# A change to a kernel

A Trainium2 kernel in raw Bass. Each change is traced through the code before it is run; then its result is given, and at the end why.

## The inputs

From the reference program:

~~~python
D_MODEL = 1024
BATCH = 1
SEQ = 256
DEPTH = 1
SSM_EXPAND = 2
SSM_D_INNER = SSM_EXPAND * D_MODEL
SSM_HEAD_DIM = 64
SSM_HEADS = SSM_D_INNER // SSM_HEAD_DIM
SSM_GROUPS = 4
SSM_HPG = SSM_HEADS // SSM_GROUPS
SSM_STATE = 128
SSM_CONV = 4
SSM_CHUNK = 128
SSM_CONV_DIM = SSM_D_INNER + 2 * SSM_GROUPS * SSM_STATE
NSA_HEADS = 16
NSA_HEAD_DIM = 64
NSA_WIDTH = NSA_HEADS * NSA_HEAD_DIM
NSA_KV_GROUPS = 2
NSA_HPG = NSA_HEADS // NSA_KV_GROUPS
NSA_KV_WIDTH = NSA_KV_GROUPS * NSA_HEAD_DIM
CMP_BLOCK = 32
CMP_STRIDE = 16
CMP_HIDDEN = 256
SEL_BLOCK = 64
SEL_TOPK = 4
WINDOW = 512
NSA_QBLOCK = 64
ROPE_THETA = 10000.0
MOE_GROUPS = 4
EXPERTS_PER_GROUP = 8
N_EXPERTS = MOE_GROUPS * EXPERTS_PER_GROUP
EXPERT_TOPK = 2
EXPERT_HIDDEN = 256
NORM_EPS = 1e-6
IN_SIZES = (SSM_D_INNER, SSM_CONV_DIM, SSM_HEADS, NSA_WIDTH, NSA_KV_WIDTH, NSA_KV_WIDTH, NSA_KV_WIDTH, NSA_KV_WIDTH, NSA_KV_WIDTH, NSA_KV_WIDTH, 3 * NSA_HEADS, D_MODEL, D_MODEL)
DEPTH_2 = 2
GRID_W = 64
def setup_inputs(seed=0):
    out = dict(first_inputs(seed))
    for name, value in second_inputs(seed + 1).items():
        if name != "x":
            out[name + "_2"] = value
    return out
def setup_inputs(seed=0):
    import zlib
    import numpy as np
    out = dict(_drawn_inputs(seed))
    spreads = {}
    factors = {'cmp_pe_k': 8.0,
     'cmp_pe_v': 8.0,
     'b_router_group': 5.32,
     'b_router_expert': 4.677,
     'norm1_g_2': 8.0,
     'norm2_g_2': 6.491,
     'ffn_conv_b_2': 7.038,
     'gqa_q_norm_g_2': 8.0,
     'gqa_k_norm_g_2': 8.0,
     'mla_q_norm_g_2': 8.0,
     'mla_kv_norm_g_2': 8.0,
     'final_norm_g_2': 2.785}
    for name, (base, spread) in spreads.items():
        noise = np.random.default_rng([zlib.crc32(name.encode()), seed]).standard_normal(out[name].shape)
        drawn = base * np.exp(spread * noise) if base else spread * noise
        out[name] = jnp.asarray(drawn.astype(out[name].dtype))
    for name, factor in factors.items():
        out[name] = (out[name] * factor).astype(out[name].dtype)
    return out
~~~

## The kernel

This version passes the check below. Parts that the changes do not touch are left out, as marked.

~~~python
import math
from contextlib import ExitStack
import numpy as np
import concourse.bass as bass
from concourse import mybir
F32 = mybir.dt.float32
I32 = mybir.dt.int32
ACT = mybir.ActivationFunctionType
ALU = mybir.AluOpType
AX = mybir.AxisListType
ds = bass.ds
P = 128
# ... lines 13 to 37 left out
FFN = 2816
FB = FFN // P
_sizes = (DIN, CONV_DIM, HEADS, NH * DH) + (NKV * DH,) * 6 + (3 * NH, D, D)
O_Z, O_XBC, O_DT, O_Q, O_KC, O_VC, O_KS, O_VS, O_KW, O_VW, O_GN, O_GS, O_GA = (
    sum(_sizes[:i]) for i in range(len(_sizes)))
SLOTW = 4096
NSLOT = 6
# ... lines 45 to 64 left out
STREAMS = {
# ... lines 66 to 68 left out
    "ada2": (24, 4096), "gqav": (1, 2048), "gqa": (4, 3072), "gqao": (4, 2048), "up": (2 * FB, 2048), "down": (16, FB * P),
# ... lines 70 to 76 left out
class Pair:
    def __init__(self, scores=None, values=None, tiles=(), branches=1, w=0, gate=None, output=None):
        self.scores, self.values, self.tiles = scores, values, tiles
        self.branches, self.w, self.gate, self.output = branches, w, gate, output
# ... lines 81 to 137 left out
def build(nc, dr):
    with ExitStack() as ctx:
# ... lines 140 to 143 left out
        banks = ctx.enter_context(nc.psum_tensor("bank", [P, 8, 512], F32))
        bank = [banks[:, i, :] for i in range(8)]
# ... lines 146 to 168 left out
        def slot(s, w=SLOTW):
            return ring[:, s * SLOTW:s * SLOTW + w]
# ... lines 171 to 174 left out
        class Place:
            def __init__(self, buf, at=0):
                self.buf, self.at = buf, at
            def __call__(self, *shape):
                n = int(np.prod(shape))
                ap = self.buf[:, self.at:self.at + n]
                self.at += n
                assert self.at <= self.buf.shape[1]
# ... lines 183 to 190 left out
        slot_landed = [sem(f"slot{i}_landed") for i in range(NSLOT)]
        slot_free = [sem(f"slot{i}_free") for i in range(NSLOT)]
        gqa_landed = [sem(f"gqa{i}_landed") for i in range(KVG)]
        gu_landed = [sem(f"gate_up{i}_landed") for i in range(2)]
        dn_landed = [sem(f"down{i}_landed") for i in range(4)]
# ... lines 196 to 198 left out
        names = """
# ... lines 200 to 212 left out
            ffn_mm ffn_acc ffn_taps ffn_silu ffn_ev stored""".split()
# ... lines 214 to 225 left out
        after_merged = pl.at
# ... lines 227 to 263 left out
        assert pl.at <= 10752
# ... lines 265 to 272 left out
        assert pl.at <= 4200
# ... lines 274 to 286 left out
        sel_a, sel_b, selm, pos = (pl(2, NE) for _ in range(4))
        cnt = pl(2)
        firsts, after, limit, spread = pl(2), pl(1), pl(1), pl(1)
        reached, passed, offset, table = pl(OVER), pl(OVER), pl(OVER), pl(2 * OVER)
        start = pl(NE)
        offset_i, over_offset_i, over_expert_i = pl(NE), pl(OVER), pl(OVER)
        pick, wpick, wpick_b = pl(2, NPOS), pl(2, NPOS), pl(NPOS)
        s_t = pl(PT, T)
        hsil, he, he_t = pl(2, P), pl(2, P), pl(2, P)
        assert pl.at <= 2 * SLOTW
        pl = Place(arena)
        o2 = pl(KD, T2)
        o2x = arena[:, 0:KD * T].rearrange("p (k t) -> p k t", k=KD)
        gqa_all = pl(KD, T2)
        gka = pl(KVG, T2)
        gva = pl(4, KVG * DH)
        gq_cos, gq_sin = pl(T), pl(T)
        pl = Place(arena)
        gq_sq, gq_std = pl(3, 512), pl(3, 512)
        pl = Place(arena, KD * T)
        mqa = pl(2 * KD, T)
        cqn = pl(3, T)
        ckvn = pl(2, T2)
        mka = [hn, pl(KD, T2)]
        pl = Place(ring[:, SLOTW:2 * SLOTW])
        mva = pl(4, 2 * KD * ND)
        pl = Place(spare, 4200)
        kr_raw, kr_roped = pl(512), pl(512)
        qcos, qsin = pl(T), pl(T)
        assert pl.at <= 2 * SLOTW
        pl = Place(spare)
        mq_raw = [pl(2, T) for _ in range(2)]
        mq_t, mq_tmp = pl(2, T), pl(2, T)
        cq_sq, ckv_sq = Place(spare)(3, T), Place(spare, 3 * T)(2, T2)
        act = Place(arena)(FB, T2)
        ffn_acc = Place(spare)(4, T2)
        def gqa_block(b, g):
            block = gqa_all[:, ds(g * 2 + b, 1), :] if b < 2 else gka[:, ds(g, 1), :]
# ... lines 325 to 330 stand in the diff
            return not isinstance(i, int) or i < end
        block = ctx.enter_context(nc.Block())
        @block.sync
        def _(sp):
# ... lines 335 to 340 stand in the diff
                        sp.wait_ge(slot_free[sl], i * per[sl] + (used[sl] + before + 1))
                        sp.dma_start(slot(sl, STREAMS[name][1]), dr[name][bass.ts(chunk(i), P), :]) \
                            .then_inc(slot_landed[sl], 16)
                if trips > 1:
                    with sp.Fori(0, trips) as i:
                        body(i)
                else:
                    body(0)
                for _, sl, _ in plan:
                    used[sl] += trips
            sp.dma_start(consts[:, :], dr["consts"]).then_inc(setup_landed, 16)
            for v in range(VT):
                r = min(P, VR - v * P)
                sp.dma_start(vec_rows[0:r, v, :], dr["vecs"][v * P:v * P + r, :]).then_inc(setup_landed, 16)
            sp.dma_start(pos_i.bitcast(I32), dr["positions"]).then_inc(setup_landed, 16)
            sp.dma_start(resid[:, :, 0:T], dr["xt"].rearrange("p (k t) -> p k t", k=KD)).then_inc(setup_landed, 16)
            def c4(q):
                return lambda i: i * 4 + q
            def c2(q):
                return lambda i: i * 2 + q
            def c1(i):
                return i
            def at(n):
                return lambda i: n + i
            stream(1, [("ada", q, at(q)) for q in range(4)])
            sp.dma_start(rows32[:, 0:2 * HEADS], dr["ssm_rows"]).then_inc(rest_landed, 16)
            sp.dma_start(rows32[:, 3 * HEADS:], dr["route_rows"]).then_inc(rest_landed, 16)
            sp.dma_start(w_small, dr["w_small"].rearrange("p (k n) -> p k n", k=KD)).then_inc(rest_landed, 16)
            sp.dma_start(c_row, dr["c_rows"][:, 0:D]).then_inc(rest_landed, 16)
            sp.dma_start(c_rows[:, :, :], dr["c_rows"][:, D:3 * D].rearrange("p (v d) -> p v d", v=2)).then_inc(rest_landed, 16)
            sp.dma_start(w_route[:, :, :], dr["w_route"].rearrange("p (k n) -> p k n", k=KD)).then_inc(rest_landed, 16)
            sp.dma_start(w_cmp2[:, :, :], dr["w_cmp2"].rearrange("p (k n) -> p k n", k=2)).then_inc(rest_landed, 16)
            sp.dma_start(resid[:, :, T:T2], dr["ctxt"].rearrange("p (k t) -> p k t", k=KD)).then_inc(rest_landed, 16)
            stream(1, [("x", 1, at(0)), ("bc", 2, at(0))])
            stream(GRP - 1, [("x", 1, at(1)), ("adat", 3, c2(0)), ("bc", 2, at(1)), ("z", 0, c1), ("adat", 3, c2(1))])
            stream(1, [("adat", 3, at(6)), ("z", 0, at(GRP - 1)), ("adat", 3, at(7))])
            stream(1, [("wso", 2, at(0)), ("gs", 3, at(0)), ("wso", 0, at(1)), ("gs", 5, at(1)), ("ada2", 1, at(0)),
                       ("ada2", 4, at(1)), ("wso", 2, at(2)), ("gs", 3, at(2)), ("ada2", 1, at(2)), ("wso", 0, at(3)),
                       ("gs", 5, at(3)), ("ada2", 4, at(3))])
            stream(1, [("cw1", 1, at(0)), ("kv", 2, at(0)), ("kv", 3, at(1)), ("ada2", 4, at(4)), ("ada2", 5, at(5)),
                       ("cw1", 0, at(1)), ("ada2", 4, at(6)), ("ada2", 5, at(7))])
            stream(4, [("q", 2, c1)])
            stream(1, [("nga", 1, at(0)), ("ada2", 0, at(8)), ("ada2", 3, at(9)), ("nga", 2, at(1)), ("nga", 1, at(2)),
                       ("ada2", 0, at(10)), ("nga", 2, at(3)), ("ada2", 3, at(11))])
            stream(2, [("wo", 3, c2(0)), ("wo", 0, c2(1))])
            def load_gate_up(i, e):
                sp.dma_start(slot(i % 2), dr["egu"][bass.ts(e, P), :]).then_inc(gu_landed[i % 2], 16)
            def load_down(i, e):
                sp.dma_start(w_down(i % 4), dr["edn"][bass.ts(e, P), :]).then_inc(dn_landed[i % 4], 16)
            sp.wait_ge(slot_free[1], used[1] + 1)
            load_gate_up(1, 1)
            sp.wait_ge(slot_free[2], used[2] + 1)
            for i in range(2):
                load_down(i, i)
            sp.wait_ge(slot_free[3], used[3] + 1)
            for i in range(2, 4):
                load_down(i, i)
            sp.wait_ge(slot_free[0], used[0] + 1)
            load_gate_up(0, 0)
            sp.wait_ge(phase, 3 * (MOE_PHASE - 1))
            sp.dma_start(iota, dr["iota"]).then_inc(s["moe_iota"], 16)
            expert = list(range(NE))
            for i in range(2, ITEMS):
                if i == NE:
                    sp.wait_ge(s["route_dve"], 6)
                if i >= NE:
                    expert.append(sp.value_load(over_expert_i.bitcast(I32)[0:1, i - NE:i - NE + 1], min_val=0, max_val=NE - 1))
                sp.wait_ge(s["moe_h"], i - 1)
                load_gate_up(i, expert[i])
                if i >= 4:
                    sp.wait_ge(s["moe_y"], i - 3)
                    load_down(i, expert[i])
            sp.wait_ge(over_landed, 32 * ITEMS)
            sp.dma_start(ys, rows_dram[0:NPOS, :].rearrange("(j p) d -> p j d", p=P)).then_inc(s["moe_back"], 16)
            sp.wait_ge(phase, 3 * MOE_PHASE)
# ... lines 416 to 442 stand in the diff
                    for sl in (1, 2, 3):
                        sp.wait_ge(slot_free[sl], used[sl] + 1)
                    for g in range(KVG):
                        sp.dma_start(w_gqa(g), dr["gqa"][bass.ts(g, P), :]).then_inc(gqa_landed[g], 16)
                    sp.wait_ge(s["q_mm"], 4 + 3 * KVG)
                    stream(2, [("gqao", 1, c2(0)), ("gqao", 2, c2(1))])
                else:
# ... lines 450 to 457 stand in the diff
        @block.tensor
        def _(pe):
            used = [0] * NSLOT
            n = counts()
            ended = [0]
            mm, tr = nc.tensor.matmul, nc.tensor.transpose
            for sl in range(4):
                pe.sem_inc(slot_free[sl], 1)
            def end_phase():
                pe.drain().then_inc(phase, 1)
                ended[0] += 1
                pe.wait_ge(phase, 3 * ended[0])
            def landed(sl, i=0):
                pe.wait_ge(slot_landed[sl], (i + used[sl] + 1) * 16)
            def free(*slots):
                for sl in slots:
                    pe.drain().then_inc(slot_free[sl], 1)
            def taken(trips, *slots):
                for sl in slots:
                    used[sl] += trips
            def dot(out, lhs, rhs, k):
                for i in range(k):
                    last = mm(out, lhs(i), rhs(i), start=i == 0, stop=i == k - 1)
                return last
            def ada_rows(b, sl, count):
                pe.wait_ge(slot_landed[sl], count * 16)
                for k in range(KD):
                    o = 32 * (k % 4)
                    last = mm(bank[b][o:o + 32, :], csil[:, k, :], slot(sl)[:, k * 512:(k + 1) * 512],
                              start=k < 4, stop=k >= 4)
                last.then_inc(s["ada_mm"], 1)
                free(sl)
            def ada_cols(out, c, buf, ncol):
                pe.wait_ge(s["ada_rows"], c + 1)
                for x in range(4):
                    last = mm(out[:, 2 * x:2 * x + ncol], row_buf[:, buf, x * P:(x + 1) * P], C("fold")[:, 0:ncol],
                              start=True, stop=True)
                last.then_inc(s["ada_cols"], 1)
# ... lines 496 to 509 left out
            def gemm(trips, slots, per, kb, rhs, w):
                q4 = len(slots) * per
                with pe.Fori(0, trips) as i:
                    for c, sl in enumerate(slots):
                        landed(sl, i)
                        for b in range(per):
                            m = c * per + b
                            pe.wait_ge(s["gemm_ev"], i * q4 + (n["gemm_mm"] + m + 1))
                            last = dot(bank[m % 4][:, 0:w],
                                       lambda k: slot(sl)[:, (k * per + b) * P:(k * per + b + 1) * P],
                                       lambda k: rhs(k), kb)
                            last.then_inc(s["gemm_mm"], 1)
                        free(sl)
                taken(trips, *slots)
                n["gemm_mm"] += trips * q4
            def gated_out(pairs, kb, rhs, gate_at):
                with pe.Fori(0, 2) as i:
                    for c, (sl, gsl) in enumerate(pairs):
# ... lines 528 to 530 left out
                        for b in range(2):
                            m = c * 2 + b
                            pe.wait_ge(s["out_ev"], i * 4 + (n["out_mm"] + m + 1))
                            dot(bank[m][:, 0:T], lambda k: slot(sl)[:, (k * 2 + b) * P:(k * 2 + b + 1) * P], rhs, kb)
                            last = dot(bank[m][:, T:T2],
                                       lambda k: slot(gsl)[:, gate_at + (k * 2 + b) * P:gate_at + (k * 2 + b + 1) * P],
# ... lines 537 to 539 left out
                for sl, gsl in pairs:
                    taken(2, *{sl, gsl})
                n["out_mm"] += 8
            def attention(pairs, per, done, outs):
                N = len(pairs)
                for p in range(N + 3):
# ... lines 546 to 550 left out
                    if 2 <= p < N + 2:
# ... lines 552 to 555 left out
                        for e in range(2):
                            for x, c in enumerate(pairs[t].tiles):
# ... lines 558 to 579 left out
            taken(1, 0, 1, 2, 3)
# ... lines 581 to 586 left out
            def project(b, sl, width, first):
                for x in range(2):
                    last = dot(bank[b][:, x * T:(x + 1) * T],
                               lambda k: slot(sl)[:, k * width + (first + x) * P:k * width + (first + x + 1) * P], hx, KD)
# ... lines 591 to 692 left out
            taken(GRP, 0, 1, 2)
            pe.wait_ge(s["ssm_sq"], GRP)
            squares()
            taken(2 * GRP, 3)
            end_phase()
            for sl in (4, 5):
                pe.sem_inc(slot_free[sl], 1)
            gated_out([(2, 3), (0, 5)], DIN // P, lambda k: ynorm[:, k, :], 0)
            taken(2, 1, 4)
            end_phase()
            def kvw(sl, x):
                return lambda k: slot(sl)[:, k * 384 + x * P:k * 384 + (x + 1) * P]
# ... lines 705 to 727 left out
            for x in range(2):
                landed(1 - x)
                for hb in range(2):
                    o = (x * 2 + hb) * 2 * NCMP
                    last = dot(bank[7][:, o:o + 2 * NCMP],
                               lambda k: slot(1 - x)[:, k * HID + hb * P:k * HID + hb * P + P],
# ... lines 734 to 736 left out
            taken(1, 0, 1, 2, 3)
            taken(2, 4, 5)
# ... lines 739 to 754 left out
            def queries(j):
# ... lines 756 to 758 left out
                for u in range(2):
                    last = dot(bank[0][:, u * T:(u + 1) * T], lambda k: slot(2)[:, (2 * k + u) * P:(2 * k + u + 1) * P], hx, KD)
# ... lines 761 to 767 left out
                for t, (u, half, qt) in enumerate(order):
# ... lines 769 to 777 left out
            taken(4, 2)
# ... lines 779 to 806 left out
            taken(2, 0, 3)
            end_phase()
            gemm(2, (3, 0), 2, KD, lambda k: merged[:, k, :], T)
# ... lines 810 to 843 left out
            def step(i):
                if i < ITEMS:
# ... lines 846 to 850 left out
                    for k in range(KD):
                        for q in range(2):
                            last = mm(bank[x][64 * q:64 * q + 64, 0:T], x_t[x][:, k, :], slot(x)[:, k * 512 + q * T:k * 512 + (q + 1) * T],
# ... lines 854 to 890 left out
            for l in range(2):
                norm(T2)
                if l == 0:
                    landed(0)
                    for t in range(4):
                        last = dot(bank[6 + t // 2][:, (t % 2) * T:(t % 2 + 1) * T], lambda k: hn_block(k)[:, t * P:(t + 1) * P],
                                   lambda k: slot(0)[:, k * T:(k + 1) * T], KD)
                    last.then_inc(s["v_mm"], 1)
                    free(0)
                    taken(1, 0)
# ... lines 901 to 945 left out
                    gemm(2, (1, 2), 2, KD, lambda k: o2[:, k, :], T2)
                else:
                    landed(0)
                    for b in range(3):
                        last = dot(bank[1 + b][:, 0:T], lambda k: slot(0)[:, k * 384 + b * P:k * 384 + (b + 1) * P],
                                   lambda k: hn_block(k)[:, 0:T], KD)
                    landed(1)
                    for b in range(2):
                        dot(bank[4 + b][:, :], lambda k: slot(1)[:, k * 288 + b * P:k * 288 + (b + 1) * P],
                            lambda k: hn[:, k, :], KD)
                    dot(bank[6][ND:QK, :], lambda k: slot(1)[:, k * 288 + 256:k * 288 + 288], lambda k: hn[:, k, :], KD) \
                        .then_inc(s["kv_mm"], 1)
                    free(0, 1)
                    taken(1, 0, 1)
# ... lines 960 to 966 left out
                    def heads(it, q, trip):
                        if upto(it, 8):
                            sl = 2 + q
                            landed(sl, trip)
                            uq = slot(sl)[:, 0:576].rearrange("p (k h c) -> p k h c", k=3, h=2)
                            ukv = slot(sl)[:, 576:1088].rearrange("p (k h c) -> p k h c", k=2, h=2)
# ... lines 973 to 986 left out
                            x = 1 - q
                            pe.wait_ge(s["q_raw"], it + 4)
                            mm(bank[4 * x][0:QK, :], C("pmla", QK), mq_raw[x][0:QK], start=True, stop=True).then_inc(s["q_rot"], 1)
                    for q in range(2):
                        heads(q, q, 0)
                    with pe.Fori(1, 4) as trip:
                        for q in range(2):
                            heads(trip * 2 + q, q, trip)
                    heads(8, 0, 4)
                    taken(4, 2, 3)
                    end_phase()
                    def mla_pair(it, qt):
                        def scores(*out):
                            for e in range(2):
                                last = mm(out[e], mqa[0:QK, 2 * it + e, qt * P:(qt + 1) * P], mla_keys(slice(0, QK), it // 2, it % 2, e),
                                          start=True, stop=True)
                            return last
                        def values(out, pt):
                            for k in range(4):
                                for e in range(2):
                                    last = mm(out[64 * e:64 * e + 64, qt * P:(qt + 1) * P],
                                              mva[:, k, it * P + e * 64:it * P + (e + 1) * 64], pt[:, e, k * P:(k + 1) * P],
                                              start=k == 0, stop=k == 3)
                            return last
                        return Pair(scores, values, tiles=[k * P for k in range(4)])
                    pe.wait_ge(s["cmp_ready"], 2)
                    attention([mla_pair(it, t) for it in range(8) for t in range(2)], 2, 48, 16)
                    end_phase()
                    gemm(2, (0, 2), 2, KD, lambda k: o2x[:, k, :], T)
                w = T2 if l == 0 else T
                norm(w)
                with pe.Fori(0, FB // 2) as i:
                    for q in range(2):
                        landed(2 + q, i)
                        pe.wait_ge(s["ffn_ev"], i * 2 + (n["ffn_ev"] + q + 1))
                        for x in range(2):
                            dot(bank[2 * q + x][:, 0:w], lambda k: slot(2 + q)[:, (2 * k + x) * P:(2 * k + x + 1) * P],
# ... lines 1024 to 1032 stand in the diff
                    return act[:, k, 0:w]
                gemm(2, (0, 1, 2, 3), 1, FB, act_block, w)
            norm(T)
            normed()
            end_phase()
        @block.scalar
        def _(act_e):
            n = counts()
            norms = [0]
            ended = [0]
            fn = nc.scalar.activation
            def end_phase():
                act_e.drain().then_inc(phase, 1)
                ended[0] += 1
                act_e.wait_ge(phase, 3 * ended[0])
            def sums(w, updated):
                b = norms[0]
                for k in range(KD):
                    if updated:
                        act_e.wait_ge(s["gemm_ev"], n["gemm_ev"] + 4 + k + 1)
                    fn(hn[:, k, 0:w], resid[:, k, 0:w], ACT.Square).then_inc(s["sq_ready"], 1)
                n["gemm_ev"] += KD * updated
                act_e.wait_ge(s["ss_ready"], b + 1)
                fn(rstd[:, 0:w], bank[7][:, 0:w], ACT.Sqrt, scale=1.0 / D, bias=C("eps")).then_inc(s["std_ready"], 1)
                norms[0] += 1
            def shifted(w, shift, layer):
                for k in range(KD):
                    act_e.wait_ge(s["hn_scaled"], n["hn_scaled"] + k + 1)
                    for part in range(w // T):
                        x = hn[:, k, part * T:(part + 1) * T]
                        last = fn(x, x, ACT.Identity, bias=ada[layer][:, shift + k, part:part + 1])
                    last.then_inc(s["hn_ready"], 1)
                n["hn_scaled"] += KD
            def norm(w, shift=None, layer=0, updated=True):
                sums(w, updated)
                if shift is not None:
                    shifted(w, shift, layer)
            def gated_out():
# ... lines 1071 to 1261 left out
            for l in range(2):
# ... lines 1263 to 1321 left out
                cw, cb = VO["ffn_conv_w_2"] + l * 3 * 2 * FB, VO["ffn_conv_b_2"] + l * 2 * FB
                with act_e.Fori(0, FB // 2) as i:
                    for q in range(2):
                        j = i * 2 + q
                        act_e.wait_ge(s["ffn_ev"], j + (n["ffn_ev"] + 1))
                        for x in range(2):
                            act_e.wait_ge(s["ffn_mm"], j * 2 + (2 * n["ffn_ev"] + x + 1))
                            fn(ffn_acc[:, 2 * q + x, 0:w], bank[2 * q + x][:, 0:w], ACT.Identity,
                               scale=cols[:, ds(j + (cw + 2 * FB + x * FB), 1)], bias=cols[:, ds(j + (cb + x * FB), 1)]) \
                                .then_inc(s["ffn_acc"], 1)
                        act_e.wait_ge(s["ffn_taps"], j + (n["ffn_ev"] + 1))
                        g = ffn_acc[:, 2 * q + 1, 0:w]
                        fn(g, g, ACT.Silu).then_inc(s["ffn_silu"], 1)
                n["ffn_ev"] += FB
# ... lines 1336 to 1363 left out
        def _(ve):
# ... lines 1365 to 1370 left out
            ve.sem_inc(s["ffn_ev"], 2)
# ... lines 1372 to 1378 left out
            def ada_bias(layer, src, chunks, first, ncol, bias):
                src = src.rearrange("p (n c) -> p n c", c=2)[:, :, 0:ncol]
                V.tensor_tensor(ada[layer][:, ds(first * 4, chunks * 4), 0:ncol], src,
# ... lines 1382 to 1384 left out
            def ada_turned(sl, landings, layer, first, x, blocks, frees, spare_banks=None):
                if landings is not None:
                    ve.wait_ge(slot_landed[sl], landings)
                ncol = 1 if layer == 0 else 2
                for b in blocks:
                    w = slot(sl)[:, b * D:(b + 1) * D]
                    for v in range(ncol):
                        if v < ncol - 1:
                            products = banks[:, spare_banks:spare_banks + 2, :].rearrange("p b n -> p (b n)")
                        else:
                            products = w
                        V.scalar_tensor_tensor(products, w, 1.0,
                                               c_row if layer == 0 else c_rows[:, v, :], ALU.mult, ALU.mult,
                                               accum_out=sums[x][:, b, v:v + 1])
                    if ncol > 1 and b < blocks[-1]:
                        ve.drain()
                ve.drain().then_inc(slot_free[sl], 1) if frees else ve.drain()
                m, lo = len(blocks), blocks[0]
                bias = VO["b_ada"] if layer == 0 else VO["ada_b_2"] + 48 * (layer - 1)
                V.tensor_tensor(ada[layer][:, ds(first + lo, m), 0:ncol], sums[x][:, lo:lo + m, 0:ncol],
                                cols[:, ds(first + (lo + bias), m)].unsqueeze(2).to_broadcast([P, m, ncol]), ALU.add)
            def modulate(layer, which, ncol, gain):
                for part in range(ncol):
                    V.scalar_tensor_tensor(mod[layer][:, which, part, :], ada[layer][:, 8 + 24 * which:16 + 24 * which, part], 1.0,
                                           cols[:, gain:gain + KD], ALU.add, ALU.mult)
                ve.drain()
            def norm(w, gain, out, shifted):
                ve.wait_ge(s["std_ready"], norms[0] + 1)
                V.reciprocal(rstd[:, 0:w], rstd[:, 0:w])
                ve.drain()
                for k in range(KD):
                    for part in range(w // T):
                        a, b = part * T, (part + 1) * T
                        last = V.scalar_tensor_tensor(out[:, k, a:b], resid[:, k, a:b], gain(part)[:, k:k + 1],
                                                      rstd[:, a:b], ALU.mult, ALU.mult)
                    last.then_inc(s["hn_scaled"] if shifted else s["hn_ready"], 1)
                norms[0] += 1
            def gated_out(first, ada_slots, taken, chunk):
                with ve.Fori(0, 2) as i:
                    for m in range(4):
                        sl = ada_slots[m // 2]
                        ada_turned(sl, i * 16 + 16 * (taken[m // 2] + 1) if m % 2 == 0 else None, 1, i * 8 + (chunk + m // 2) * 4,
                                   m // 2, range(2) if m % 2 == 0 else range(2, 4), m % 2 == 1, 6)
                        ve.wait_ge(s["out_sig"], i * 4 + (n["out_mm"] + m + 1))
                        dst = merged[:, ds(i * 4 + m, 1), :].rearrange("p a t -> p (a t)")
                        if first:
                            V.tensor_tensor(dst, bank[m][:, 0:T], out_sig[:, m, :], ALU.mult).then_inc(s["out_ev"], 1)
                        else:
                            V.tensor_tensor(out_tmp[:, m % 2, :], bank[m][:, 0:T], out_sig[:, m, :], ALU.mult)
# ... lines 1434 to 1442 stand in the diff
                            dst = resid[:, ds(i * per_trip + m, 1), a:b].rearrange("p a t -> p (a t)")
                            last = V.scalar_tensor_tensor(
                                dst, bank[m % 4][:, a:b],
                                ada[layer][:, ds(i * per_trip + (gate + m), 1), part:part + 1].rearrange("p a t -> p (a t)"),
                                dst, ALU.mult, ALU.add)
                        last.then_inc(s["gemm_ev"], 1)
                n["gemm_mm"] += trips * per_trip
            def attention(pairs, per, done, output):
                N = len(pairs)
                for p in range(N + 4):
                    if p < N:
                        u = pairs[p]
                        x = 2 * (p % 2)
                        ve.wait_ge(s["att_S"], done + p + 1)
                        V.tensor_reduce(nmax[p % 3][:, :, 0:u.branches],
                                        banks[:, x:x + 2, 0:u.branches * u.w].rearrange("p e (b k) -> p e b k", b=u.branches),
                                        AX.X, ALU.max, negate=True).then_inc(s["att_max"], 1)
                    if 1 <= p < N + 1:
                        t = p - 1
                        u = pairs[t]
                        ve.wait_ge(s["att_exp"], 2 * (done + t + 1))
                        fac = pfac[t % 3][:, :, 0:u.branches]
                        V.reciprocal(fac, psum_[t % 3][:, :, 0:u.branches])
                        ve.drain()
                        if u.gate is not None:
                            V.tensor_tensor(fac, fac, u.gate, ALU.mult)
                            ve.drain()
                        for e in range(2):
                            for b in range(u.branches):
                                pb = probs[t % 3][:, e, b * u.w:(b + 1) * u.w]
                                last = V.tensor_scalar(pb, pb, fac[:, e, b:b + 1], None, ALU.mult)
                        last.then_inc(s["att_scaled"], 1)
                    if p >= 4 and (p - 4) % per == per - 1:
                        g = (p - 4) // per
                        ve.wait_ge(s["att_O"], done + p - 3)
                        output(g, bank[6 + g % 2]).then_inc(s["att_ev"], 1)
            ve.wait_ge(setup_landed, 16 * SETUP_DMAS)
            V.tensor_copy(pos_f, pos_i.bitcast(I32))
# ... lines 1481 to 1570 left out
            def group(g, last_group):
# ... lines 1572 to 1597 left out
                ada_turned(3, g * 32 + 32, 0, g * 8 + 16, 0, range(4), True)
# ... lines 1599 to 1615 left out
                ada_turned(3, g * 32 + 48, 0, g * 8 + 20, 1, range(4), True)
# ... lines 1617 to 1629 left out
            for x in range(2):
                ada_turned(4 + x, 16 * 3, 1, 16 + 4 * x, x, range(4), True, 6)
# ... lines 1632 to 1643 left out
            for x, name in enumerate(("cmp_pe_k", "cmp_pe_v")):
# ... lines 1645 to 1654 left out
            for x in range(2):
                ada_turned(4 + x, 16 * 4, 1, 24 + 4 * x, x, range(4), True, 5)
# ... lines 1657 to 1704 left out
            def nsa_pair(j, u, qt):
                gate = gsel[:, j, 8:24].rearrange("p (b n) -> p n b", b=2)[:, 4 * u + qt:4 * u + qt + 3:2, :]
                return Pair(branches=2, w=P * (qt + 1), gate=gate)
# ... lines 1708 to 1712 left out
            gemm(2, 4, T, 16)
# ... lines 1714 to 1865 left out
            for l in range(2):
                ve.drain()
                for which, name in enumerate(("norm1_g_2", "norm2_g_2")):
                    modulate(1 + l, which, 2, VO[name] + KD * l)
                norm(T2, lambda part: mod[1 + l][:, 0, part, :], hn, True)
                if l == 0:
# ... lines 1872 to 1900 left out
                    gemm(2, 4, T2, 16, 1)
                else:
# ... lines 1903 to 1922 left out
                    def heads(it, q):
                        if since(it, 1):
                            x = 1 - q
                            ve.wait_ge(s["q_raw"], it + 4)
                            V.tensor_tensor(mq_t[0:QK], mq_raw[x][0:QK], qcos[0:QK].unsqueeze(1).to_broadcast([QK, 2, T]), ALU.mult)
                            ve.wait_ge(s["q_rot"], it + 16)
                            V.tensor_tensor(mq_tmp[0:QK], bank[4 * x][0:QK, :].rearrange("p (a t) -> p a t", a=2),
                                            qsin[0:QK].unsqueeze(1).to_broadcast([QK, 2, T]), ALU.mult)
                            ve.drain()
                            V.tensor_tensor(mqa[0:QK, ds(it * 2 - 2, 2), :], mq_t[0:QK], mq_tmp[0:QK], ALU.add)
                            ve.drain().then_inc(s["q_roped"], 1)
                    for q in range(2):
                        heads(q, q)
                    with ve.Fori(1, 4) as trip:
                        for q in range(2):
                            heads(trip * 2 + q, q)
                    heads(8, 0)
                    end_phase()
                    attention([Pair(branches=1, w=512) for _ in range(16)], 2, 48,
                              lambda g, b: V.tensor_copy(o2x[:, g, :], b[:, 0:T]))
                    end_phase()
                    gemm(2, 4, T, 16, 2)
                w = T2 if l == 0 else T
                norm(w, lambda part: mod[1 + l][:, 1, part, :], hn, True)
                cw = VO["ffn_conv_w_2"] + l * 3 * 2 * FB
                with ve.Fori(0, FB // 2) as i:
                    for q in range(2):
                        j = i * 2 + q
                        for tap in (0, 2):
                            for x in range(2):
                                if tap == 0:
                                    ve.wait_ge(s["ffn_acc"], j * 2 + (2 * n["ffn_ev"] + x + 1))
                                u = bank[2 * q + x][:, 0:w].rearrange("p (a t) -> p a t", t=T)
                                a = ffn_acc[:, 2 * q + x, 0:w].rearrange("p (a t) -> p a t", t=T)
                                uu, aa = (u[:, :, 0:T - 1], a[:, :, 1:T]) if tap == 0 else (u[:, :, 1:T], a[:, :, 0:T - 1])
                                V.scalar_tensor_tensor(aa, uu, cols[:, ds(j + (cw + tap * 2 * FB + x * FB), 1)], aa,
                                                       ALU.mult, ALU.add)
                            ve.drain() if tap == 0 else ve.drain().then_inc(s["ffn_taps"], 1)
# ... lines 1961 to 1972 stand in the diff
    import concourse.bacc as bacc
    from concourse.bass_utils import run_bass_kernel_spmd as run
    x = {k: np.asarray(v) for k, v in inputs.items()}
    def rows(a):
        return np.broadcast_to(a, (P,) + a.shape)
    w_in, up, down, ada2 = x["w_in"][0], x["ffn_w_up_2"], x["ffn_w_down_2"], x["ada_w_2"]
    vec = dict(x)
    vec["d_skip"] = np.repeat(x["d_skip"], HD)
    for name in ("gqa_q_norm_g_2", "gqa_k_norm_g_2"):
        vec[name] = np.tile(x[name], 2)
    def span(o, i, w):
        return o + i * w, o + (i + 1) * w
    def turned(w, i):
        return w[:, i * 512:(i + 1) * 512].T.reshape(4, P, D).transpose(1, 0, 2).reshape(P, 4 * D)
    n256 = [span(0, i, 256) for i in range(4)]
    g_in, u_q, u_kv = x["gqa_w_in_2"][0], x["mla_w_uq_2"][0], x["mla_w_ukv_2"][0]
    wg, wu, wd = x["w_exp_gate"][0], x["w_exp_up"][0], x["w_exp_down"][0]
    o_b, o_c = O_XBC + DIN, O_XBC + DIN + GRP * ST
    mla_in = x["mla_w_in_2"][0]
    wide = np.zeros((P, 3072 - 2304), np.float32)
    chunks = {
        "ada": [pack(x["w_ada"][0], span(0, i, 512)) for i in range(4)],
        "adat": [turned(x["w_ada"][0], i) for i in range(4, 12)],
        "z": [pack(w_in, span(O_Z, g, 512)) for g in range(4)],
        "x": [pack(w_in, span(O_XBC, g, 512)) for g in range(4)],
        "bc": [pack(w_in, span(o_b, g, P), span(o_c, g, P)) for g in range(4)],
        "wso": [pack(x["w_ssm_out"][0], c) for c in n256],
        "gs": [pack(w_in, span(O_GS, i, 256)) for i in range(4)],
        "kv": [pack(w_in, span(O_KC, i, 384)) for i in range(2)],
        "cw1": [pack(x["cmp_w1_k"][0]), pack(x["cmp_w1_v"][0])],
        "q": [pack(w_in, span(O_Q, j, P), span(O_Q, 4 + j, P)) for j in range(4)],
        "nga": [np.concatenate([pack(x["w_nsa_out"][0], c), pack(w_in, span(O_GA, i, 256))], axis=1)
                for i, c in enumerate(n256)],
        "wo": [pack(x["w_o"][0], c) for c in n256],
        "egu": [pack(np.concatenate([wg[e][:, 0:P], wu[e][:, 0:P], wg[e][:, P:FH], wu[e][:, P:FH]], axis=1)) for e in range(NE)],
        "edn": [pack(wd[e]) for e in range(NE)],
        "ada2": [turned(ada2[i // 12], i % 12) for i in range(24)],
        "gqav": [pack(g_in, (1280, 1536))],
        "gqa": [pack(g_in, span(0, g, 256), span(1024, g, 64), span(1024, g, 64)) for g in range(4)],
        "gqao": [pack(x["gqa_w_out_2"][0], c) for c in n256],
        "up": [pack(up[i // FB], span(0, i % FB, P), span(FFN, i % FB, P)) for i in range(2 * FB)],
        "down": [pack(down[i // 8], span(0, i % 8, P)) for i in range(16)],
# ... lines 2015 to 2034 left out
    sent, dr = {}, {}
    for name, a in arrays.items():
        sent[f"in_{name}"] = np.ascontiguousarray(a)
        dr[name] = nc.dram_tensor(f"in_{name}", a.shape, mybir.dt.from_np(a.dtype), kind="ExternalInput").ap()
    dr["out"] = nc.dram_tensor("out", (P, KD * T), F32, kind="ExternalOutput").ap()
    build(nc, dr)
    got = run(nc, [sent], core_ids=[0]).results[0]["out"]
    return np.ascontiguousarray(got.reshape(P, KD, T).transpose(2, 1, 0).reshape(1, T, D))
~~~

## The check

Each version is built for the chip and then run in the instruction-level simulator with its race detector on. The run must end, and the outputs must be finite and agree with the reference within bounds. A version can fail by a data race, a semaphore race, a deadlock, NaN or inf, wrong values, a read of memory that it has not written, or a refusal by the build. The simulator fills memory that was never written with NaN and refuses most reads of bytes that still belong to an earlier tile.

## Change 1, to the kernel above

~~~diff
--- before.py
+++ after.py
@@ -325,6 +325,7 @@
             return block.rearrange("p a t -> p (a t)")
         def mla_keys(rows, trip, q, hh):
             return mka[q][rows, ds(trip * 2 + hh, 1), :].rearrange("p a t -> p (a t)")
+        nth = {}
         def since(i, first):
             return not isinstance(i, int) or i >= first
         def upto(i, end):
@@ -335,6 +336,8 @@
             used = [0] * NSLOT
             def stream(trips, plan):
                 per = {sl: sum(e[1] == sl for e in plan) for _, sl, _ in plan}
+                for x, (name, sl, chunk) in enumerate(plan):
+                    nth[name, chunk(0)] = used[sl] + sum(e[1] == sl for e in plan[:x]) + 1
                 def body(i):
                     for x, (name, sl, chunk) in enumerate(plan):
                         before = sum(e[1] == sl for e in plan[:x])
@@ -416,27 +419,15 @@
             def up_stream(l):
                 def load(j, q):
                     sp.dma_start(slot(2 + q, STREAMS["up"][1]), dr["up"][bass.ts(j, P), :]).then_inc(slot_landed[2 + q], 16)
-                def load_ada(i, sl):
-                    sp.dma_start(slot(sl), dr["ada2"][bass.ts(i, P), :]).then_inc(slot_landed[sl], 16)
                 for q in range(2):
                     sp.wait_ge(slot_free[2 + q], used[2 + q] + 1)
                     load(FB * l + q, q)
-                if l == 0:
-                    for sl in range(2):
-                        sp.wait_ge(slot_free[sl], used[sl] + 1)
-                        load_ada(12 if sl == 0 else 23, sl)
                 with sp.Fori(1, FB // 2) as i:
                     for q in range(2):
                         sp.wait_ge(s["ffn_mm"], i * 4 + (2 * FB * l + 2 * q - 2))
                         load(i * 2 + (FB * l + q), q)
-                    if l == 0:
-                        sp.wait_ge(slot_free[0], i + (used[0] + 1))
-                        load_ada(i + 12, 0)
                 for q in range(2):
                     used[2 + q] += 1
-                if l == 0:
-                    used[0] += FB // 2
-                    used[1] += 1
             for l in range(2):
                 if l == 0:
                     stream(1, [("gqav", 0, c1)])
@@ -450,8 +441,21 @@
                     stream(1, [("mla", 0, at(0)), ("mla", 1, at(1))])
                     stream(4, [("mlah", 2, c2(0)), ("mlah", 3, c2(1))])
                     stream(2, [("mlao", 0, c2(0)), ("mlao", 2, c2(1))])
+                if l == 0:
+                    sp.wait_ge(slot_free[2], used[2] + 1)
+                    sp.wait_ge(slot_free[3], used[3] + 1)
+                    stream(1, [("ada2", 5, at(12))])
                 up_stream(l)
-                stream(2, [("down", q, (lambda q: lambda i: i * 4 + q + 8 * l)(q)) for q in range(4)])
+                if l == 0:
+                    stream(1, [("down", q, at(q)) for q in range(2)])
+                    sp.wait_ge(s["ffn_ev"], FB + 2)
+                    stream(1, [("ada2", 4, at(13)), ("down", 2, at(2)), ("ada2", 5, at(14)), ("down", 3, at(3)),
+                               ("ada2", 4, at(15)), ("ada2", 5, at(16)), ("down", 0, at(4)), ("ada2", 4, at(17)),
+                               ("down", 1, at(5)), ("ada2", 5, at(18)), ("ada2", 4, at(19)), ("down", 2, at(6)),
+                               ("ada2", 5, at(20)), ("down", 3, at(7)), ("ada2", 4, at(21)), ("ada2", 5, at(22)),
+                               ("ada2", 4, at(23))])
+                else:
+                    stream(2, [("down", q, (lambda q: lambda i: i * 4 + q + 8)(q)) for q in range(4)])
             sp.wait_ge(phase, 3 * LAST_PHASE)
             sp.dma_start(dr["out"].rearrange("p (k t) -> p k t", k=KD), resid[:, :, 0:T]).then_inc(s["stored"], 16)
             sp.wait_ge(s["stored"], 16)
@@ -1024,9 +1028,6 @@
                                 lambda k: hn_block(k)[:, 0:w], KD).then_inc(s["ffn_mm"], 1)
                 free(2, 3)
                 taken(FB // 2, 2, 3)
-                if l == 0:
-                    taken(FB // 2, 0)
-                    taken(1, 1)
                 n["ffn_ev"] += FB
                 def act_block(k):
                     pe.wait_ge(s["ffn_ev"], n["ffn_ev"] + 2 - FB + max(k + 1, FB - 1))
@@ -1434,9 +1435,23 @@
                             ve.drain()
                             V.tensor_tensor(dst, dst, out_tmp[:, m % 2, :], ALU.add).then_inc(s["out_ev"], 1)
                 n["out_mm"] += 8
-            def gemm(trips, per_trip, w, gate, layer=0):
+            def down_ada(i, m):
+                def sums_of(x, blocks, frees):
+                    sl = 5 - x % 2
+                    ada_turned(sl, i * 48 + 16 * (nth["ada2", 12 + x % 2] + x // 2) if blocks[0] == 0 else None, 2,
+                               i * 24 + 4 * x, x % 2, blocks, frees, 6)
+                x = 3 * (m // 2)
+                if m % 2 == 0:
+                    sums_of(x, range(4), True)
+                    sums_of(x + 1, range(2), False)
+                else:
+                    sums_of(x + 1, range(2, 4), True)
+                    sums_of(x + 2, range(4), True)
+            def gemm(trips, per_trip, w, gate, layer=0, beside=None):
                 with ve.Fori(0, trips) as i:
                     for m in range(per_trip):
+                        if beside is not None:
+                            beside(i, m)
                         ve.wait_ge(s["gemm_mm"], i * per_trip + (n["gemm_mm"] + m + 1))
                         for part in range(w // T):
                             a, b = part * T, (part + 1) * T
@@ -1961,12 +1976,8 @@
                         ve.wait_ge(s["ffn_silu"], j + (n["ffn_ev"] + 1))
                         V.tensor_tensor(act[:, ds(j, 1), 0:w].rearrange("p a t -> p (a t)"), ffn_acc[:, 2 * q, 0:w],
                                         ffn_acc[:, 2 * q + 1, 0:w], ALU.mult).then_inc(s["ffn_ev"], 1)
-                        if l == 0:
-                            ada_turned(0, i * 16 + 16 * 14 if q == 0 else None, 2, i * 4, q, range(2 * q, 2 * q + 2), q == 1, 6)
                 n["ffn_ev"] += FB
-                if l == 0:
-                    ada_turned(1, 16 * 13, 2, 44, 0, range(4), True, 6)
-                gemm(2, 4, w, 40, 1 + l)
+                gemm(2, 4, w, 40, 1 + l, down_ada if l == 0 else None)
             norm(T, lambda part: cols[:, VO["final_norm_g_2"]:VO["final_norm_g_2"] + KD], resid, False)
             end_phase()
 def kernel(**inputs):
~~~

### Trace

1. The hunks, in order.
- `nth = {}`: a build-time table, filled by `stream` and read by the vector program.
- `stream` records, per (name, first chunk), the landing number in its slot. No instruction is added.
- `up_stream` loses the ada2 loads (slots 0 and 1), their waits, and the `used[0]`, `used[1]` additions.
- Before `up_stream(0)`: waits on `slot_free[2]` and `[3]`, then ada2 chunk 12 into slot 5. After it: a mixed plan of down chunks in slots 0-3 and ada2 13-23 in slots 4 and 5, behind `ffn_ev >= FB + 2`.
- PE drops `taken(FB // 2, 0)` and `taken(1, 1)`.
- DVE gains `down_ada`, called through `beside` in `gemm`. It touches slots 4 and 5, `sums`, `ada[2]` and PSUM banks 6 and 7.
- DVE loses the ada_turned calls in and after the FFN loop.

2. Is `nth` filled in time? `@block.sync` stands before the vector program. The keys needed are ("ada2", 12) and ("ada2", 13). `at(12)(0)` is 12, `at(13)(0)` is 13. Both exist once the sync body has been traced.

3. What are the landing numbers? Slot 4 earlier carries ada2 1, 3, 4, 6, so `used[4]` is 4. Slot 5 carries gs 1, gs 3, ada2 5, 7, so `used[5]` is 4. This agrees with `ada_turned(4 + x, 16 * 4, ...)`. Chunk 12 is landing 5 of slot 5, and chunk 13 is landing 5 of slot 4. The wait is `i * 48 + 16 * (nth + x // 2)`:
- i=0: x=0 gives 80 on slot 5 (12), x=1 gives 80 on slot 4 (13), x=2 gives 96 on slot 5 (14), x=5 gives 112 on slot 4 (17).
- i=1: x=0 gives 128 on slot 5, landing 8 (18). x=5 gives 160 on slot 4, landing 10 (23).
The plan places even chunks in slot 5 and odd ones in slot 4. The counts match.

4. Are the columns right? `first = i * 24 + 4 * x` runs 0 to 44, four columns each, so 48 are covered. Chunk x+1 of each group is split into blocks 0-1 without a free and blocks 2-3 with one. Each chunk is freed once. `sums[x % 2]` alternates, and each `ada_turned` drains before its final add, so the same-engine reads of the sums are fenced.

5. Do slots 0-3 still balance? SP no longer adds 11 to `used[0]` or 1 to `used[1]`, PE no longer adds them, and DVE no longer frees these slots. PE landings, SP waits and frees shrink together. The hand-written 16*14 and 16*13 went with their calls. `up_stream` still adds one to `used[2]` and `used[3]`, matching the one `free(2, 3)`.

6. Does the new stream deadlock? Ada 14 needs 12 freed, at m=0. Ada 15 needs 13 freed, at m=1, after evacuation 0, which of the down chunks needs only down 0. Ada 16 needs 14 freed at m=1. Ada 17 needs 15, at m=2, after evacuation 1 (down 1). Ada 18 needs 16, at m=3, after evacuation 2 (down 2). Ada 19 needs 17, also m=3. Ada 20 needs 18, at trip 1 m=0, after evacuation 3 (down 3). That same m=0 also needs 19, which is issued before 20. Ada 21 and 22 need 19 and 20, at m=1, after evacuation 4; down 4 is already queued. Ada 23 needs 21, at m=2, after evacuation 5. Every load precedes in SP order whatever waits for it, so no cycle exists.

7. Does slot 4 or 5 overwrite live scratch? `Place(spare, 4200)` and the bound 2*SLOTW fit `spare` being the last two slots, though its definition is left out. `ffn_acc` is 4*512 = 2048 columns from the start, inside slot 4. Chunk 13 waits for `ffn_ev >= 24`: two initial credits plus 22 completed products, each attached to the last reader of `ffn_acc`. Closed. Chunk 12 in slot 5 could meet attention scratch. Its wait on `slot_free[2]` asks for the last gqao chunk to be consumed, which is after the attention results. The exact phase line there is left out, but nothing printed contradicts the order.

8. Who else uses banks 6 and 7 while `down_ada` runs? With `ncol` 2, v=0 takes `products = banks[:, 6:8, :]`, so every block writes 512 words into bank 6 and 512 into bank 7. `gemm` itself uses banks 0-3. The next user is the norm at the start of l=1: ACT does `fn(rstd[:, 0:w], bank[7][:, 0:w], ACT.Sqrt, ...)` after `ss_ready`, so PE places the sum of squares in bank 7.

9. When may PE begin that sum? In `sums`, ACT waits `gemm_ev >= n["gemm_ev"] + 4 + k + 1` for k=0, which is met after evacuation 0, then writes `hn[:, 0]` and raises `sq_ready`. ACT therefore squares while the down gemm is running. PE is held inside its gemm by `pe.wait_ge(s["gemm_ev"], i * q4 + (n["gemm_mm"] + m + 1))`. With four initial credits, output 7 waits only for evacuation 3, the last of trip 0. PE can then finish outputs 4-7 and fall into `norm(T2)`.

10. Where is DVE then? After evacuation 3 come the turned chunks 18-23, 24 blocks, each with a 1024-wide product into banks 6 and 7. Down 7 is queued on SP ahead of ada 21, 22 and 23. PE can finish output 7 while DVE still has trip 1's m=1 to m=3 blocks to do. With `sq_ready` already raised for the early k, the first accumulating matmul into bank 7 meets DVE writes there.

11. Can something order them? The PE norm body is in the lines left out. If it waited for all eight `sq_ready` before its first matmul, the last square would follow evacuation 7, and DVE issues its last product before that. The one-increment-per-k protocol points instead to a wait per k, with k=0 ordered only behind evacuation 0. No printed wait ties PE's first bank 7 write to DVE's products. The removed version finished its bank 6/7 products before evacuation 0, so the early squares were safe there. The Trainium skill's PSUM page says TensorE writing and VectorE accessing one bank and quadrant at once is a collision, not an arbitration. Both cover bank 7 across the partitions.

12. Is `ada[2]` ready for l=1? DVE drains before `modulate(1 + l, ...)`, and ACT's shift waits on `hn_scaled`, raised later by DVE. The gemm reads `ada[1]`, not `ada[2]`. Closed.

13. Weighing. Counts, slots, columns and the stream order close. The fault is bank 7: DVE scratch products now run through the second trip of the down gemm, while ACT and PE begin the next norm from the first evacuated rows. It stands if PE's hidden norm waits square by square, as the increments suggest. The forecast is an unordered PE/DVE write pair in PSUM bank 7, found before any value is compared.

Verdict before the run: it fails with a data race (chance of passing: 24 in 100).

### Result

The version failed with a data race.

~~~text
PsumBankConflict: PSUM bank conflict (core 0): PE WRITE(bank) and the earlier DVE WRITE(bank) both use PSUM bank 7, partitions 0-31, and nothing orders them: the earlier instruction is DVE instruction #1323 and engine PE is only synchronized with DVE instructions through #1271.
Prior Instruction I-11865 : DVE TensorScalarPtr out=[dt.float32@bank_set+3072:[[4096, 128], [1, 1024]], dt.float32@ada_sum_set+14:[[16, 128], [1, 1]]] in=[dt.float32@ring_set+19456:[[24576, 128], [1, 1024]], 1, dt.float32@c_rows_set:[[2048, 128], [1, 1024]]] op0=AluOpType.mult reverse0=False op1=AluOpType.mult reverse1=False apply_transpose=False is_tensor_scalar_addr=False is_scalar_tensor_tensor=True is_tensor_tensor_scan=False negate_second_output=False 
Current Instruction I-4902 :  PE Matmult wait:S[sq_ready]>=41 out=[dt.float32@bank_set+3584:[[4096, 128], [1, 512]]] in=[dt.float32@hn_set:[[4096, 128], [1, 512]], dt.float32@consts_set+128:[[2478, 128], [1, 128]]] start_tensor_calc=True stop_tensor_calc=False tile_size=(128, 128) tile_position=(0, 0) 
~~~

## Trying a fix

Step 11 found this. PE's Matmult in bank 7, waiting `sq_ready` >= 41, begins the next `norm(T2)`. DVE's I-11865, instruction #1323, is `down_ada`'s block 3 product from slot 4 over banks 6 and 7; PE is ordered only through #1271. The scratch must leave bank 7.

~~~diff
--- before.py
+++ after.py
@@ -1440,5 +1440,5 @@
                     sl = 5 - x % 2
                     ada_turned(sl, i * 48 + 16 * (nth["ada2", 12 + x % 2] + x // 2) if blocks[0] == 0 else None, 2,
-                               i * 24 + 4 * x, x % 2, blocks, frees, 6)
+                               i * 24 + 4 * x, x % 2, blocks, frees, 4)
                 x = 3 * (m // 2)
                 if m % 2 == 0:
~~~

The products move to banks 4 and 5. The down gemm uses banks 0-3 and the norm bank 7. PE next writes banks 4 and 5 from `hn`, whose scaling by DVE follows every product. Earlier users of these banks are closed by the attention's phase end. Semaphore counts and SBUF space stay unchanged. The remaining risk is a fault in slots 4 and 5 that the first one hid, or a left-out use of the two banks. Chance of passing: 88 in 100.

The patched version passed the check.

The run confirms that with the products in banks 4 and 5 the check finds no fault; the patched version was not run on a chip. The patch cures the fault, adds no order and gives up no part of the change. The forecast's "Earlier users of these banks are closed by the attention's phase end" rests, for l=0, on left-out lines, and the pass supports only that the check found no conflict there.

## Why change 1 failed

The deciding rule is the check's own: two engines may not use one PSUM bank and the same partitions unordered. The Trainium skill's PSUM page adds that such a TensorE write against a VectorE write raises `PSUM_COLLISION` and mostly drops the vector write. On a chip the two writes would collide whenever they met in time; the failing version was not run on one. Before the change, DVE issued all these products ahead of evacuation 0, so the `gemm_ev` wait before the first square covered them too.

The trace in hindsight. Steps 8 to 11 decided it and hold: products in banks 6 and 7, early squares, PE released by evacuation 3, then no ordering of DVE's last products before the norm sum.

Step 11 inferred a wait per k for the left-out PE norm body. The message settles that doubt: the matmul with `start_tensor_calc=True` waits for 41, one square past forty. Step 7 rested on the unprinted definition of `spare` and on left-out phase lines; the patched version keeps those slots and stream waits and passes, so the check found no fault there.

To carry over. When vector work with PSUM scratch is moved into a gemm whose rows are released one by one, check the scratch banks against the next phase's matmuls, which may start before the last row is released.
